# A change to a kernel

A Trainium2 kernel in Tile for eight cores. Each change is traced through the code before it is run; then its result is given, and at the end why.

## The inputs

From the reference program:

~~~python
D_MODEL = 1024
BATCH = 1
SEQ = 512
DEPTH = 2
GRID_W = 64
GLA_HEADS = 4
GLA_DK = 64
GLA_DV = 128
GLA_RANK = 16
GLA_TAU = 16.0
GLA_CHUNK = 64
NA_HEADS = 8
NA_DH = 64
WIN_H = 8
WIN_W = 16
Q_BLOCK_W = 16
K_BLOCK_W = 32
N_EXPERTS = 32
N_GROUPS = 4
EXPERTS_PER_GROUP = N_EXPERTS // N_GROUPS
TOP_K = 2
D_EXPERT = 512
MOE_BLOCK = 128
GLA_QK_W = GLA_HEADS * GLA_DK
GLA_V_W = GLA_HEADS * GLA_DV
NA_W = NA_HEADS * NA_DH
MIX_W = GLA_V_W + NA_W
IN_W = 2 * GLA_QK_W + 2 * GLA_V_W + 2 * GLA_RANK + 3 * NA_W
EPS = 1e-6
NEG = -1e30
kernel_name = "hybrid_gla_natten_grouped_moe_encoder"
_drawn_inputs = setup_float32
def setup_float32(seed: int = 0) -> dict:
    key = jax.random.key(0)
    ks = jax.random.split(key, 20)
    nrm = lambda k, s: jax.random.normal(k, s, jnp.float32)
    D = D_MODEL
    return {
        "x": nrm(ks[0], (BATCH, SEQ, D)),
        "c": nrm(ks[1], (BATCH, D)),
        "w_ada": nrm(ks[2], (DEPTH, D, 6 * D)) * (0.5 * D ** -0.5),
        "b_ada": nrm(ks[3], (DEPTH, 6 * D)) * 0.02,
        "attn_norm": 1.0 + 0.05 * nrm(ks[4], (DEPTH, D)),
        "ffn_norm": 1.0 + 0.05 * nrm(ks[5], (DEPTH, D)),
        "w_in": nrm(ks[6], (DEPTH, D, IN_W)) * D ** -0.5,
        "gla_gate_w": nrm(ks[7], (DEPTH, 2, GLA_RANK, GLA_QK_W)) * GLA_RANK ** -0.5,
        "gla_gate_b": 0.1 * nrm(ks[8], (DEPTH, 2, GLA_QK_W)),
        "gla_out_norm": 1.0 + 0.05 * nrm(ks[9], (DEPTH, GLA_DV)),
        "na_q_norm": 1.0 + 0.05 * nrm(ks[10], (DEPTH, NA_DH)),
        "na_k_norm": 1.0 + 0.05 * nrm(ks[11], (DEPTH, NA_DH)),
        "na_rpb": 0.02 * nrm(ks[12], (DEPTH, NA_HEADS, 2 * WIN_H - 1, 2 * WIN_W - 1)),
        "w_out": nrm(ks[13], (DEPTH, MIX_W, D)) * MIX_W ** -0.5,
        "router_w": nrm(ks[14], (D, N_EXPERTS)) * D ** -0.5,
        "router_b": 0.01 * nrm(ks[15], (N_EXPERTS,)),
        "w1": nrm(ks[16], (DEPTH, N_EXPERTS, D, D_EXPERT)) * D ** -0.5,
        "w3": nrm(ks[17], (DEPTH, N_EXPERTS, D, D_EXPERT)) * D ** -0.5,
        "w2": nrm(ks[18], (DEPTH, N_EXPERTS, D_EXPERT, D)) * D_EXPERT ** -0.5,
    }
def setup_float32(seed=0):
    import zlib
    import numpy as np
    out = dict(_drawn_inputs(seed))
    spreads = {}
    factors = {'na_q_norm': 8.0, 'na_k_norm': 4.388, 'na_rpb': 8.0}
    for name, (base, spread) in spreads.items():
        noise = np.random.default_rng([zlib.crc32(name.encode()), seed]).standard_normal(out[name].shape)
        drawn = base * np.exp(spread * noise) if base else spread * noise
        out[name] = __import__('jax').numpy.asarray(drawn.astype(out[name].dtype))
    for name, factor in factors.items():
        out[name] = (out[name] * factor).astype(out[name].dtype)
    return out
def setup_inputs():
    return {k: jnp.asarray(v).astype(jnp.bfloat16) for k, v in setup_float32(0).items()}
~~~

## The kernel

This version passes the check below. Parts that the changes do not touch are left out, as marked.

~~~python
import numpy as np
import ml_dtypes
import concourse.bass as bass
from concourse import mybir
F32 = mybir.dt.float32
BF = mybir.dt.bfloat16
U16 = mybir.dt.uint16
FP = mybir.dt.float16
ACTF = mybir.ActivationFunctionType
ALU = mybir.AluOpType
AX = mybir.AxisListType
RG = [list(range(8))]
C = 64
I32 = mybir.dt.int32
EPS = 1e-6
NEG = -1e30
BLK = [0, 8, 24, 32]
def input_shard_spec():
    eight = ("core_a", "core_b", "hbm")
    return {
        "gla_gate_w": (None, None, None, ("core_a", "core_b")),
        "gla_gate_b": (None, None, ("core_a", "core_b")),
        "na_rpb": (None, eight, None, None),
        "w1": (None, eight, None, None),
        "w3": (None, eight, None, None),
        "w2": (None, eight, None, None),
    }
# ... lines 28 to 39 left out
    same = (a // 64) == (b // 64)
# ... lines 41 to 65 left out
DUMP = None
def kernel(tc, ins, outs):
# ... lines 68 to 72 left out
    with st:
        EN = mybir.EngineType
        st.enter_context(tc.manual_schedule(engines={EN.PE, EN.Activation, EN.DVE, EN.SP, EN.Pool}))
# ... lines 76 to 78 left out
        sb = st.enter_context(tc.sbuf_pool(name="sb", bufs=1))
        ps = st.enter_context(tc.psum_pool(name="ps", bufs=7))
        pw = st.enter_context(tc.psum_pool(name="pw", bufs=1))
        def T(shape, dt=F32, tag=None, bufs=None, name=None):
            return sb.tile(list(shape), dt, tag=tag or name, name=name or tag, bufs=bufs)
        def PS(name="b", dt=F32):
            return ps.tile([128, 512 if dt == F32 else 1024], dt, tag="b", name=name)
        def dump(nm, ap):
            if DUMP is not None and nm in DUMP:
                dd = nc.dram_tensor("d_" + nm, list(ap.shape), ap.dtype)
                sp.dma_start(out=dd[tuple(slice(None) for _ in ap.shape)], in_=ap)
        def mm(out, lhsT, rhs, start, stop, **kw):
            return pe.matmul(out, lhsT, rhs, start=start, stop=stop, skip_group_check=True, **kw)
        wmz = T([128, 512], BF, name="wmz")
        dve.memset(wmz[:], 0.0)
        wps = pw.tile([128, 512], F32, name="wps")
        def warm(n):
            for _ in range(n):
                mm(wps[:], wmz[:, 0:128], wmz[:], True, True)
# ... lines 98 to 102 left out
        def CC(k):
            return cst[:, coff[k][0]:coff[k][1]]
        ident, ones = CC("ident"), CC("ones")
        def gate(dma, on):
            tc.add_manual_dep(dma.ins, on.ins.name, mybir.DependencyInfo(mybir.DependencyClass.Sync, mybir.DependencyReason.DATA), reason="load order")
        pend = []
        def ld(out, in_):
            d = sp.dma_start(out=out, in_=in_)
            while pend:
                gate(d, pend.pop())
            return d
        def after(inst):
            pend[:] = [inst]
        zt = T([16, 64], BF, name="zt")
        pool.memset(zt[:], 0.0)
        rpb = [nc.dram_tensor(f"rpbpad{l}", [16, 64], BF) for l in range(2)]
# ... lines 119 to 121 left out
        def load_wada(l, part):
            n, off = ((256, 0), (512, 2048))[part]
            w = T([128, 8, n], BF, tag=f"wada{part}")
            src = ins["w_ada"][l].rearrange("(p k) c -> p k c", p=128)
            for h in range(2 + 2 * part):
                q = 4 - 2 * part
                ld(w[:, q * h:q * h + q], src[:, q * h:q * h + q, bass.ds(pid * n + off, n)])
            return w
# ... lines 130 to 142 left out
        def load_win_b(l, w):
            src = ins["w_in"][l].rearrange("(k p) c -> p k c", p=128)
            hg = (pid // 2) * 64
            w["fm"] = T([128, 8, 4, 128], BF, tag="wfm")
            ld(w["fm"][:, :, 2, 0:64], src[:, :, bass.ds(pid * 64 + 1568, 64)])
            ld(w["fm"][:, :, 2, 64:128], src[:, :, bass.ds(pid * 64 + 2080, 64)])
            ld(w["fm"][:, :, 3, 0:64], src[:, :, bass.ds(pid * 64 + 1024, 64)])
            ld(w["fm"][:, :, 3, 64:128], src[:, :, bass.ds(pid * 64 + 2592, 64)])
            ld(w["zv"][:, :, 128:192], src[:, :, bass.ds(pid * 64 + 512, 64)])
            ld(w["zv"][:, :, 192:256], src[:, :, bass.ds(hg + 256, 64)])
            ld(w["fm"][:, :, 0, 0:64], src[:, :, bass.ds(hg, 64)])
        def dup_win(w):
            for h in range(2):
                pool.tensor_copy(w["fm"][:, :, 1, 64 * h:64 * h + 64], w["zv"][:, :, 192:256])
            pool.tensor_copy(w["fm"][:, :, 0, 64:128], w["fm"][:, :, 0, 0:64])
        def load_wout(l):
            big = T([128, 4, 4, 1024], BF, tag="w2b", name="wout")
            w = big[:, 0:2].rearrange("p a k c -> p (a k) c")
            for h in range(2):
                src = ins["w_out"][l, h * 512:(h + 1) * 512].rearrange("(s p) c -> p s c", p=64)
                for g in range(4):
                    ld(w[h * 64:h * 64 + 64, 2 * g:2 * g + 2], src[:, 2 * g:2 * g + 2])
            return w
        def load_mats(l, ws, *which):
            for e, i in which:
                nm = ("w1", "w3", "w2")[i]
                n = (8, 8, 4)[i]
                if nm not in ws:
                    ws[nm] = T([128, 4, n, 4096 // n], BF, tag=nm + "b", name=nm)
                src = ins[nm][l, e].rearrange("(k p) c -> p k c", p=128)
                for h in range(4):
                    q = n // 4
                    ld(ws[nm][:, e, q * h:q * h + q], src[:, q * h:q * h + q])
# ... lines 176 to 192 left out
        def bcast(out, in_, **kw):
            with tc.collective(replica_groups=RG, shared_outs=[out], sems=1) as cc:
                (r,) = cc.sems
                inc = cc.remote_dma_broadcast_einops(out, in_, remote_sem=r, **kw)
                cc.wait_inc(r, inc, acquire=[out])
# ... lines 198 to 204 left out
        for t in range(4):
            junk = T([128, 1024], BF, tag="f2", bufs=8, name="junk")
            if t % 2 == 0:
                act.activation(junk[:], xtok[:, t], ACTF.Square, accum_out=ss4[:, t:t + 1])
            else:
                dve.scalar_tensor_tensor(junk[:], xtok[:, t], 1.0, xtok[:, t], ALU.mult, ALU.mult, accum_out=ss4[:, t:t + 1])
        ce = T([128, 8], F32, name="ce")
        act.activation(ce[:], cT[:], ACTF.Exp, scale=-1.0)
        dve.tensor_scalar(ce[:], ce[:], 1.0, None, ALU.add)
        dve.reciprocal(ce[:], ce[:])
        cact = T([128, 8], FP, name="cact")
        dve.tensor_tensor(cact[:], ce[:], cT[:], ALU.mult)
        rs4 = T([128, 4], F32, name="rs4")
        rsqrt(nc, act, rs4[:], ss4[:], 1.0 / 1024, EPS)
        xn = T([128, 4, 1024], FP, tag="g8", bufs=4, name="xn")
        for t in range(4):
            dve.tensor_scalar(xn[:, t], xtok[:, t], rs4[:, t:t + 1], None, ALU.mult)
# ... lines 222 to 224 left out
        def hp_group(k2):
            hp = PS("hp", FP)
            for k in (2 * k2, 2 * k2 + 1):
                for t in range(4):
                    o = (k % 2) * 512 + t * 128
                    pe.transpose(hp[:, o:o + 128], xn[:, t, k * 128:(k + 1) * 128], idh[:])
                hps.append(hp[:, (k % 2) * 512:(k % 2) * 512 + 512])
        def mod_send(m):
            bcast(m[1][:], m[0][:], repeat="R p j -> S p R j")
        def mod_mv(l, w, part, go=True):
# ... lines 235 to 240 left out
            i_ = dve.tensor_copy(ms[:], mp[:, 0:n])
            mod = T([128, 8, n], F32, tag=f"mod{part}", bufs=2)
            if not go:
                return (ms, mod), i_
            mod_send((ms, mod))
            return mod, i_
        def mod_post(l, part, mod):
            n = (2, 4)[part]
            mv = mod[:].rearrange("p r j -> p (r j)")
            o = 48 * l + 16 * part
            dve.tensor_tensor(mv, mv, bcol[:, o:o + 8 * n], ALU.add)
            return mv
        def mod_a(l, mod):
            mv = mod_post(l, 0, mod)
            s1 = T([128, 8], F32, tag="s1", bufs=2)
            dve.scalar_tensor_tensor(s1[:], mv[:, 8:16], 1.0, vcol[:, 8 * l:8 * l + 8], ALU.add, ALU.mult)
            return dict(sh1=mv[:, 0:8], s1=s1)
        def mod_b(l, mod, d):
            mv = mod_post(l, 1, mod)
            d.update(g1=mv[:, 0:8], sh2=mv[:, 8:16], sc2=mv[:, 16:24], g2=mv[:, 24:32])
        def mod_c(l, d):
            s2 = T([128, 8], F32, tag="s2", bufs=2)
            dve.scalar_tensor_tensor(s2[:], d["sc2"], 1.0, vcol[:, 16 + 8 * l:24 + 8 * l], ALU.add, ALU.mult)
            wr = T([128, 8, 32], F32, tag="wr", bufs=2)
            pool.tensor_tensor(wr[:], rw32[:], s2[:].unsqueeze(2).to_broadcast([128, 8, 32]), ALU.mult)
            cp = PS("cp")
            for k in range(8):
                mm(cp[0:64, 0:32], d["sh2"][:, k:k + 1].to_broadcast([128, 64]), rw32[:, k, :], k == 0, k == 7)
            cvec = T([64, 32], F32, tag="cvec", bufs=2)
            dve.tensor_copy(cvec[:], cp[0:64, 0:32])
            d["s2"], d["wr"], d["cvec"] = s2, wr, cvec
        def prep_wz(w, l_, mid=lambda: None):
# ... lines 273 to 275 left out
            mid()
            lt = T([32, 8, 128], BF, tag="f2", bufs=8, name="lt")
            act.copy(lt[:], tp[0:32, :].rearrange("p (k c) -> p k c", k=8))
            for h in range(2):
# ... lines 280 to 282 left out
                if h == 0 or l_ == 1:
                    act.copy(w["zv"][:, 4 * h:4 * h + 4, 0:128], zp[:].rearrange("p (k c) -> p k c", k=4))
                else:
                    dve.tensor_copy(w["zv"][:, 4:8, 0:128], zp[:].rearrange("p (k c) -> p k c", k=4))
        mda, ia = mod_mv(0, wada0, 0)
# ... lines 288 to 302 left out
        for l in range(2):
            ld(rpb[l][0:15, 16:47], ins["na_rpb"][l, 0])
        xo_tok = T([64, 1024], BF, tag="f2", bufs=8, name="xo_tok")
        nam = T([128, 768], BF, tag="f2", bufs=8, name="nam")
        ld(nam[:], namd[:, :])
        ld(xo_tok[:], ins["x"][0, bass.ds(pid * 64, 64), :])
# ... lines 309 to 313 left out
        for l in range(2):
            bt = T([128, 8, 64], BF, tag="h1", bufs=10, name="biasT")
            for b in range(2):
                base = rpb[l][0:1, 8 * b:8 * b + 1]
                src = bass.AP(base.tensor, base.offset, [[64, 8], [1, 8], [1, 512]])
                ld(bt[64 * b:64 * b + 64].rearrange("p a c -> p (a c)"), src)
            biasT.append(bt)
        wadab0 = load_wada(0, 1)
        wout0 = load_wout(0)
        moe0 = {}
        load_mats(0, moe0, (0, 0), (0, 1), (1, 0), (1, 1))
        hT = T([128, 8, 512], FP, tag="g8", bufs=4, name="hT")
        for k in range(8):
            if k in (0, 1, 7):
                act.activation(hT[:, k, :], hps[k], ACTF.Identity, bias=mod0["sh1"][:, k:k + 1], scale=mod0["s1"][:, k:k + 1])
            else:
                dve.tensor_scalar(hT[:, k, :], hps[k], mod0["s1"][:, k:k + 1], mod0["sh1"][:, k:k + 1], ALU.mult, ALU.add)
        dup_win(win0)
        rw32 = T([128, 8, 32], F32, name="rw32")
        rbb = T([64, 32], F32, name="rbb")
        xT0 = T([128, 8, 64], F32, tag="xT", bufs=2)
        for l in range(2):
            b2 = T([128, 3, 256], BF, name=f"biasM{l}")
            for ty in range(3):
                pool.tensor_tensor(b2[:, ty].rearrange("p (b k c) -> p k b c", b=4, k=8),
                                   biasT[l][:, :, [16, 8, 0][ty]:[16, 8, 0][ty] + 32].rearrange("p k (b c) -> p k b c", b=4),
                                   nam[:].rearrange("p (a k b c) -> p a k b c", a=3, k=8, b=4)[:, ty], ALU.add)
            biasT[l] = b2
        pool.tensor_copy(rw32[:], rwb[:])
        md = {}
        def gap0():
            warm(3)
            mod_b(0, md["b0"], mod0)
            xp = PS("xp", BF)
            for k in range(8):
                pe.transpose(xp[:, k * 64:(k + 1) * 64], xo_tok[:, k * 128:(k + 1) * 128], ident[0:64, 0:64])
            act.copy(xT0[:], xp[:, 0:512].rearrange("p (k t) -> p k t", k=8))
            rbp = PS("rbp")
            mm(rbp[0:64, 0:32], ones[0:1, 0:64], rbrow[:], True, True)
            dve.tensor_copy(rbb[:], rbp[0:64, 0:32])
            mod_c(0, mod0)
            warm(1)
        def mid0():
            md["b0"], _ = mod_mv(0, wadab0, 1)
        def gap1():
            warm(3)
            mod_b(1, md["b1"][1], mod1)
            mod_c(1, mod1)
            warm(4)
        def mixer(l, hT, w, bt, gap, hook, mid, hook2):
            def fm(i):
                o = PS("fm")
                for k in ((0, 2, 1, 3, 4, 5, 7, 6) if l == 0 and i == 2 else range(8)):
                    rhs = hT[:, k, :]
                    if i >= 2:
                        rhs = rhs.rearrange("p (r b c) -> p b r c", r=8, b=8)
                    mm(o[:], w["fm"][:, k, i, :], rhs, k == 0, k == (6 if l == 0 and i == 2 else 7))
                return o
            nap = fm(2)
# ... lines 373 to 375 left out
            for t in range(4):
                o = zv[t // 2][:, (t % 2) * 256:(t % 2) * 256 + 256]
                for k in range(8):
                    mm(o, hT[:, k, t * 128:(t + 1) * 128], w["zv"][:, k, :], k == 0, False)
                mm(o[:, 0:128], ones[0:1, 0:128], w["gb"][:], False, True)
            msp = PS("msp")
            mm(msp[:], CC("bd64"), sq[:], True, True)
            za = T([128, 512], F32, tag="f2", bufs=8, name="za")
            zh = [z[:].rearrange("p (t c) -> p t c", t=2)[:, :, 0:128] for z in zv]
            vh = [z[:].rearrange("p (t c) -> p t c", t=2)[:, :, 128:256].rearrange("p t (a c) -> p t a c", a=2) for z in zv]
            la = T([128, 4, 128], BF, tag="h1", bufs=10, name="la")
            for h in range(2):
                act.activation(za[:, 256 * h:256 * h + 256].rearrange("p (t c) -> p t c", t=2), zh[h], ACTF.Abs)
            act.activation(za[:], za[:], ACTF.Exp, scale=-1.0)
            act.activation(za[:], za[:], ACTF.Ln, bias=1.0)
            for h in range(2):
                dve.scalar_tensor_tensor(la[:, 2 * h:2 * h + 2], zh[h], 0.0,
                                         za[:, 256 * h:256 * h + 256].rearrange("p (t c) -> p t c", t=2), ALU.min, ALU.subtract)
            rsn = T([128, 512], F32, tag="f2", bufs=8, name="rsn")
            rsqrt(nc, act, rsn[:], msp[:], 1.0, EPS)
            qp = fm(0)
# ... lines 397 to 417 left out
            for h in range(2):
                act.copy(vk[:, 2 * h:2 * h + 2], vh[h])
            ea = T([128, 512], F32, tag="f2", bufs=8, name="ea")
            eb = T([128, 512], F32, tag="f2", bufs=8, name="eb")
            act.activation(ea[:], bfm[:], ACTF.Exp)
            act.activation(eb[:], bfm[:], ACTF.Exp, scale=-1.0)
            kh = T([128, 4, 2, 64], BF, tag="h1", bufs=10, name="kh")
            dve.tensor_tensor(kh[:], ek[:], vk[:, :, 1:2, :].to_broadcast([128, 4, 2, 64]), ALU.mult)
            nmax = T([128, 4], F32, tag="nmax")
            nsum = T([128, 4], F32, tag="nsum")
            P = T([128, 4, 256], FP, tag="f2", bufs=8, name="Pna")
            nas = []
            for h in range(2):
                sp_ = PS("nas")
                nas.append(sp_)
                for j in range(2):
                    n = 2 * h + j
                    mm(sp_[:, j * 256:(j + 1) * 256], CC("anti"), bt[:, [0, 1, 1, 2][n]], j == 0, False)
                for j in range(2):
                    n = 2 * h + j
                    mm(sp_[:, j * 256:(j + 1) * 256], qT[:, n * 128:(n + 1) * 128], kT[:, BLK[n] * 8:BLK[n] * 8 + 256], False, True)
            up = PS("up")
            upv = up[:, 0:256].rearrange("p (s c) -> p s c", s=4)
# ... lines 441 to 451 left out
            U = T([128, 3, 64], F32, tag="U")
# ... lines 453 to 457 left out
            for n in range(4):
                dve.tensor_scalar(P[:, n], P[:, n], nsum[:, n:n + 1], None, ALU.mult)
            dve.scalar_tensor_tensor(U[:, 1], U[:, 0], sce[:, 1, 0:1], U[:, 1], ALU.mult, ALU.add)
            dve.scalar_tensor_tensor(U[:, 2], U[:, 1], sce[:, 2, 0:1], U[:, 2], ALU.mult, ALU.add)
            for s_ in range(1, 4):
                dve.tensor_scalar(Sc[0:64, s_, :], U[0:64, s_ - 1, :], sce[0:64, s_, 1:2], None, ALU.mult)
# ... lines 464 to 478 left out
            act.copy(vT[64:128, :], ggp[64:128, :])
            ge = T([64, 512], F32, tag="f2", bufs=8, name="ge")
            act.activation(ge[:], ggp[0:64, :], ACTF.Exp, scale=-1.0)
            act.activation(ge[:], ge[:], ACTF.Ln, bias=1.0)
            act.activation(ge[:], ge[:], ACTF.Exp, scale=-1.0)
            vnp = PS("vnp", FP)
            for i in range(7):
                pe.transpose(vnp[:, i * 64:(i + 1) * 64], vT[64:128, i * 64:i * 64 + 128], idh[64:128, 64:128])
            PT = T([128, 8, 128], FP, tag="f2", bufs=8, name="PTna")
# ... lines 488 to 493 left out
            for c in range(4):
                cs = slice(c * 128, (c + 1) * 128)
                mm(og[0:64, cs], vk[:, c, 0, :], sT[:, c, :], True, False)
                mm(og[0:64, cs], Sc[:, c, :], qd[:, cs], False, True)
            for n in range(4):
                for h in range(2):
# ... lines 500 to 506 left out
            hook2(i_s)
            recv = T([128, 8, 128], BF, tag="f2", bufs=8, name="recv")
            bcast(recv[:], send[:], rearrange="R p S f -> S p R f")
            gap()
            return recv
        def attn_out(l, recv, xT, mod, wout):
            rv = recv[0:64].rearrange("p (h a) f -> p h a f", a=2)
            sqr = T([64, 4, 2, 64], BF, tag="h1", bufs=10, name="sqr")
# ... lines 515 to 528 left out
            for g, h in ((0, 0), (0, 1), (1, 0), (1, 1)):
# ... lines 530 to 532 left out
                if g == 1:
                    for m in range(4):
                        k = 4 * h + m
                        dve.scalar_tensor_tensor(x1[:, k], ops[h][:, m * 64:(m + 1) * 64], mod["g1"][:, k:k + 1], xT[:, k], ALU.mult, ALU.add)
                    hs = slice(4 * h, 4 * h + 4)
                    act.activation(sq[:, hs], x1[:, hs], ACTF.Square)
            return x1, sq
        def ssum(sq, tok):
# ... lines 541 to 546 left out
            r = T([128, 65], F32, tag="rsd")
            n = 65 if tok else 64
            if tok:
                act.activation(r[:, 0:64], p[:, 0:64], ACTF.Ln, scale=1.0 / 1024, bias=EPS)
                act.activation(r[0:64, 64:65], p[0:64, 64:65], ACTF.Ln, scale=1.0 / 1024, bias=EPS)
                act.activation(r[0:64, 64:65], r[0:64, 64:65], ACTF.Exp, scale=-0.5)
                act.activation(r[:, 0:64], r[:, 0:64], ACTF.Exp, scale=-0.5)
            else:
                rsqrt(nc, act, r[:, 0:64], p[:, 0:64], 1.0 / 1024, EPS)
            return r
        def moe(l, x1, sq1, mod, ws, last, hook, mida, midb, mide, late, lasth):
# ... lines 558 to 560 left out
            for h in range(2):
                for k in range(4 * h, 4 * h + 4):
                    mm(lp[0:64, 0:32], x1[:, k, :], mod["wr"][:, k, :], k == 0, k == 7)
                for k in range(4 * h, 4 * h + 4):
                    mm(p2[0:64, 0:1], sq1[:, k, :], ones[:, 0:1], k == 0, k == 7)
                for k in range(4 * h, 4 * h + 4):
                    mm(p[:, 0:64], ones, sq1[:, k, :], k == 0, k == 7)
            r = T([128, 65], F32, tag="rsd")
            act.activation(r[0:64, 64:65], p2[0:64, 0:1], ACTF.Ln, scale=1.0 / 1024, bias=EPS)
            act.activation(r[0:64, 64:65], r[0:64, 64:65], ACTF.Exp, scale=-0.5)
            act.activation(r[:, 0:64], p[:, 0:64], ACTF.Ln, scale=1.0 / 1024, bias=EPS)
            act.activation(r[:, 0:64], r[:, 0:64], ACTF.Exp, scale=-0.5)
            t = T([128, 8, 64], F32, tag="f2", bufs=8, name="wot")
            bc = lambda ap, a, b: ap[:, a:b].unsqueeze(2).to_broadcast([128, b - a, 64])
            rb = lambda a, b: r[:, 0:64].unsqueeze(1).to_broadcast([128, b - a, 64])
            pool.tensor_tensor(t[:, 5:8], x1[:, 5:8], bc(mod["s2"], 5, 8), ALU.mult)
            lg = T([64, 32], F32, tag="lg")
            dve.scalar_tensor_tensor(lg[:], lp[0:64, 0:32], r[0:64, 64:65], mod["cvec"][:], ALU.mult, ALU.add)
            act.activation(lg[:], lg[:], ACTF.Exp, scale=-1.0)
            h2 = T([128, 8, 64], FP, tag="h1", bufs=10, name="h2own")
            dve.tensor_tensor(t[:, 0:5], x1[:, 0:5], rb(0, 5), ALU.mult)
            for k in (3, 4):
                act.activation(h2[:, k], t[:, k], ACTF.Identity, bias=mod["sh2"][:, k:k + 1], scale=mod["s2"][:, k:k + 1])
            dve.tensor_tensor(t[:, 0:3], t[:, 0:3], bc(mod["s2"], 0, 3), ALU.mult)
            dve.tensor_tensor(h2[:, 0:3], t[:, 0:3], bc(mod["sh2"], 0, 3), ALU.add)
            pool.tensor_tensor(t[:, 5:8], t[:, 5:8], rb(5, 8), ALU.mult)
            pool.tensor_tensor(h2[:, 5:8], t[:, 5:8], bc(mod["sh2"], 5, 8), ALU.add)
            g4 = lambda ap: ap.rearrange("p (g e) -> p g e", g=4)
            dve.tensor_scalar(lg[:], lg[:], 1.0, None, ALU.add)
            dve.reciprocal(lg[:], lg[:])
            sel = T([64, 4, 8], F32, tag="sel")
            dve.tensor_tensor(sel[:], g4(lg[:]), g4(rbb[:]), ALU.add)
            m8 = T([64, 4, 8], F32, tag="m8")
            for g in range(4):
                dve.max(m8[:, g], sel[:, g])
            gs = T([64, 4], F32, tag="gs")
            gm = T([64, 1], F32, tag="gm")
            dve.tensor_tensor(gs[:], m8[:, :, 0], m8[:, :, 1], ALU.add)
            dve.tensor_reduce(gm[:], gs[:], AX.X, ALU.max)
            dve.tensor_scalar(gs[:], gs[:], gm[:], 1e30, ALU.is_lt, ALU.mult)
            dve.tensor_tensor(gs[:], gs[:], m8[:, :, 1], ALU.add)
            mk = T([64, 4, 8], F32, tag="mk")
            dve.tensor_tensor(mk[:], sel[:], gs[:].unsqueeze(2).to_broadcast([64, 4, 8]), ALU.is_ge)
# ... lines 604 to 606 left out
            G = T([128, 32], BF, tag="G")
# ... lines 608 to 616 left out
            act.copy(ht[:], tp[:, 0:512])
            h2a = T([128, 8, 512], FP, tag="g8", bufs=4, name="h2all")
            with tc.collective(replica_groups=RG, shared_outs=[Gr[:], h2a[:]], sems=3) as cc:
                ra, rb, rc = cc.sems
                ib = cc.remote_dma_broadcast_einops(h2a[:, :, 0:256], ht[:, 0:256], remote_sem=rb, repeat="R p f -> S p R f")
# ... lines 622 to 630 left out
            rk = PS("rk")
            mm(rk[:, 0:32], CC("btri"), msk[:], True, False)
            for d in range(1, 8):
                mm(rk[:, 4 * d:32], CC("bones"), msk[:, 0:32 - 4 * d], False, d == 7)
            for R in range(8):
                mm(rk[:, 64:68], CC("bones"), msk[:, 4 * R:4 * R + 4], False, R == 7)
            r1 = T([128, 32, 2], FP, tag="r1")
            dve.scalar_tensor_tensor(r1[:], rk[:, 0:32].unsqueeze(2).to_broadcast([128, 32, 2]), 1.0,
                                     msk[:].unsqueeze(2).to_broadcast([128, 32, 2]), ALU.add, ALU.mult)
            P = T([128, 8, 4, C], BF, tag="g8", bufs=4, name="P")
            iov = CC("iota").rearrange("p (c b) -> p c b", b=2).unsqueeze(1)
            def onehot(q):
                pq = P[:, 2 * q:2 * q + 2].rearrange("p r e (c b) -> p (r e) c b", b=2)
                dve.tensor_tensor(pq, iov[:, :, 0:C // 2].to_broadcast([128, 8, C // 2, 2]),
                                  r1[:, 8 * q:8 * q + 8, :].unsqueeze(2).to_broadcast([128, 8, C // 2, 2]), ALU.is_equal)
# ... lines 646 to 649 left out
            hix = T([128, 2], F32, tag="hix")
            hii = T([128, 2], I32, tag="hii")
            ovr = T([128, 4], F32, tag="ovr")
            r4 = T([128, 8, 2], BF, tag="r4")
# ... lines 654 to 656 left out
            hbc = hot[:].unsqueeze(1)
            dve.scalar_tensor_tensor(cnt[:], CC("i04"), 0.125, rk[:, 64:68], ALU.mult, ALU.add)
            onehot(1)
            dve.tensor_reduce(cmx[:], cnt[:], AX.X, ALU.max)
# ... lines 661 to 663 left out
            dve.tensor_tensor(r4e[:], r1[:].rearrange("p (r e) b -> p r b e", e=4), hbc.unsqueeze(1).to_broadcast([128, 8, 2, 4]), ALU.mult)
            dve.tensor_reduce(r4[:], r4e[:], AX.X, ALU.add)
            P4 = T([128, 8, C], BF, tag="h1", bufs=10, name="P4")
            dve.tensor_tensor(P4[:].rearrange("p r (c b) -> p r c b", b=2), iov[:, :, C // 2:C].to_broadcast([128, 8, C // 2, 2]),
                              r4[:].unsqueeze(2).to_broadcast([128, 8, C // 2, 2]), ALU.is_equal)
            dve.scalar_tensor_tensor(r4e[:, 0, 0, :], hot[:], 1.0, CC("i04"), ALU.mult, ALU.mult, accum_out=hix[:, 0:1])
            dve.scalar_tensor_tensor(ovr[:], hot[:], -float(C), cnt[:], ALU.mult, ALU.add)
            dve.tensor_reduce(hix[:, 1:2], ovr[:], AX.X, ALU.max)
            dve.tensor_copy(hii[:], hix[:])
            midb()
            PG = T([64, 32, C], BF, tag="g8", bufs=4, name="PG")
            PG4 = T([64, 8, C], BF, tag="h1", bufs=10, name="PG4")
            pool.tensor_tensor(PG[:], P[0:64].rearrange("p r e c -> p (r e) c"),
                               Gr[0:64].rearrange("p r e -> p (r e)").unsqueeze(2).to_broadcast([64, 32, C]), ALU.mult)
            pool.tensor_tensor(g4e[:], Gr[0:64], hot[0:64].unsqueeze(1).to_broadcast([64, 8, 4]), ALU.mult)
            PT = T([128, 3, 512], BF, tag="PT")
            def ptrans():
                for ti in range(2):
                    tp = PS("ptt", BF)
                    for R in range(8):
                        pe.transpose(tp[:, R * 64:R * 64 + 64], PG[:, 4 * R + 2 * ti:4 * R + 2 * ti + 2, :].rearrange("p e c -> p (e c)"), ident[0:64, 0:64])
                    (dve.tensor_copy, act.copy)[ti](PT[:, ti], tp[:, 0:512])
            def ptrans4():
                tp = PS("ptt", BF)
                for R in range(8):
                    pe.transpose(tp[0:64, R * 64:R * 64 + 64], PG4[:, R, :], ident[0:64, 0:64])
                act.copy(PT[0:64, 2], tp[0:64, 0:512])
            XT = T([128, 8, 4 * C], FP, tag="g8", bufs=4, name="XT")
            for g in range(2):
                A, B = PS("gA"), PS("gB")
                for i in range(2):
                    j = 2 * g + i
                    for R in range(8):
                        mm(A[:, 256 * i:256 * i + 256], h2a[0:64, R, j * 128:(j + 1) * 128], P[0:64, R].rearrange("p e c -> p (e c)"), R == 0, R == 7)
                        mm(B[:, 256 * i:256 * i + 256], h2a[64:128, R, j * 128:(j + 1) * 128], P[64:128, R].rearrange("p e c -> p (e c)"), R == 0, R == 7)
                act.copy(XT[:, 2 * g:2 * g + 2], A[:].rearrange("p (i c) -> p i c", i=2))
                dve.tensor_copy(XT[:, 2 * g + 4:2 * g + 6], B[:].rearrange("p (i c) -> p i c", i=2))
            dve.tensor_reduce(g4[:], g4e[:], AX.X, ALU.add)
            pool.tensor_tensor(PG4[:], P4[0:64], g4[:].unsqueeze(2).to_broadcast([64, 8, C]), ALU.mult)
            XT4 = T([128, 8, C], FP, tag="h1", bufs=10, name="XT4")
            A, B = PS("gA"), PS("gB")
            for j in range(4):
                for R in range(8):
                    mm(A[:, C * j:C * j + C], h2a[0:64, R, j * 128:(j + 1) * 128], P4[0:64, R], R == 0, R == 7)
                    mm(B[:, C * j:C * j + C], h2a[64:128, R, j * 128:(j + 1) * 128], P4[64:128, R], R == 0, R == 7)
            act.copy(XT4[:, 0:4], A[:, 0:4 * C].rearrange("p (i c) -> p i c", i=4))
            dve.tensor_copy(XT4[:, 4:8], B[:, 0:4 * C].rearrange("p (i c) -> p i c", i=4))
            def silu(h1, h3, n, p, sg=None, hm=None):
                if sg is None:
                    sg = T([128, 512], F32, tag="f2", bufs=8, name="sg")
                    hm = T([128, 512], BF, tag="h1", bufs=10, name="hm")
                sv = sg[0:p, 0:n]
                act.activation(sv, h1, ACTF.Exp, scale=-1.0)
                act.activation(sv, sv, ACTF.Ln, bias=1.0)
                act.activation(sv, sv, ACTF.Exp, scale=-1.0)
                dve.tensor_tensor(sv, sv, h1, ALU.mult)
                dve.tensor_tensor(hm[0:p, 0:n], sv, h3, ALU.mult)
                return hm
            def extra_passes(OV, w1, w3, w2):
                b1, b2 = PS("xa"), PS("xb")
                tp = PS("xt", FP)
                tq = PS("xq", BF)
                Px = T([128, 8, C], BF, tag="h1", bufs=10, name="Px")
                PGx = T([64, 8, C], BF, tag="h1", bufs=10, name="PGx")
                Xx = T([128, 8, C], FP, tag="h1", bufs=10, name="Xx")
                PTx = T([64, 512], BF, tag="h1", bufs=10, name="PTx")
                hm = T([128, 512], BF, tag="h1", bufs=10, name="hmx")
                hTx = T([128, 4, C], BF, tag="h1", bufs=10, name="hTx")
                X = T([64, 1024], FP, tag="f2", bufs=8, name="X")
                yx = T([64, 1024], BF, tag="f2", bufs=8, name="yx")
                sg = T([128, 512], F32, tag="f2", bufs=8, name="sgx")
                rkf = T([128, 32], F32, tag="rkf")
                rkx = T([128, 32], F32, tag="rkx")
                lim = T([128, 4], F32, tag="lim")
                lmx = T([128, 1], F32, tag="lmx")
                lmi = T([128, 1], I32, tag="lmi")
                re = lambda t: t[:].rearrange("p (r e) -> p r e", e=4)
                dve.tensor_copy(rkf[:], r1[:, :, 0])
                dve.tensor_scalar(rkx[:], rkf[:], C + 0.5, None, ALU.is_gt)
                dve.tensor_tensor(re(rkx), re(rkx), hot[:].unsqueeze(1).to_broadcast([128, 8, 4]), ALU.mult)
                dve.scalar_tensor_tensor(rkx[:], rkf[:], 2 * C + 0.5, rkx[:], ALU.is_lt, ALU.mult)
                dve.tensor_scalar(rkx[:], rkx[:], -1.0, 1.0, ALU.mult, ALU.add)
                dve.tensor_tensor(rkf[:], rkf[:], rkx[:], ALU.mult)
                dve.tensor_scalar(lim[:], ovr[:], C + 0.5, None, ALU.is_gt)
                dve.tensor_tensor(lim[:], lim[:], cnt[:], ALU.mult)
                dve.tensor_reduce(lmx[:], lim[:], AX.X, ALU.max)
                dve.tensor_copy(lmi[:], lmx[:])
                dve.memset(OV[:], 0.0)
                top = nc.values_load(lmi[0:1, 0:1], min_val=0, max_val=512)
                with tc.For_i(C, top, C):
                    dve.tensor_scalar(rkf[:], rkf[:], -float(C), None, ALU.add)
                    with tc.For_i(0, 4, 1) as e:
                        one = lambda ap: ap.rearrange("p a c -> p (a c)")
                        dve.tensor_tensor(Px[:], CC("iota")[:, 0:C].unsqueeze(1).to_broadcast([128, 8, C]),
                                          re(rkf)[:, :, bass.ds(e, 1)].to_broadcast([128, 8, C]), ALU.is_equal)
                        dve.tensor_tensor(PGx[:], Px[0:64], Gr[0:64, :, bass.ds(e, 1)].to_broadcast([64, 8, C]), ALU.mult)
                        for h, b in ((0, b1), (1, b2)):
                            for R in range(8):
                                mm(b[0:64, :], Px[64 * h:64 * h + 64, R, :], h2a[64 * h:64 * h + 64, R, :], R == 0, R == 7)
                            act.copy(X[:, 512 * h:512 * h + 512], b[0:64, :])
                        for k in range(8):
                            pe.transpose(tp[:, C * k:C * k + C], X[:, 128 * k:128 * k + 128], idh[0:64, 0:64])
                        act.copy(Xx[:], tp[:, 0:8 * C].rearrange("p (k c) -> p k c", k=8))
                        for R in range(8):
                            pe.transpose(tq[0:64, R * 64:R * 64 + 64], PGx[:, R, :], ident[0:64, 0:64])
                        act.copy(PTx[:], tq[0:64, 0:512])
                        for w, b in ((w1, b1), (w3, b2)):
                            for k in range(8):
                                mm(b[0:64, :], Xx[:, k, :], one(w[:, bass.ds(e, 1), k, :]), k == 0, k == 7)
                        silu(b1[0:64, :], b2[0:64, :], 512, 64, sg, hm)
                        for m in range(4):
                            pe.transpose(tq[:, C * m:C * m + C], hm[0:64, m * 128:(m + 1) * 128], ident[0:64, 0:64])
                        act.copy(hTx[:], tq[:, 0:4 * C].rearrange("p (m c) -> p m c", m=4))
                        for nh, b in ((0, b1), (1, b2)):
                            for m in range(4):
                                mm(b[0:64, :], hTx[:, m, :], one(w2[:, bass.ds(e, 1), m, nh * 512:(nh + 1) * 512]), m == 0, m == 3)
                            act.copy(yx[:, nh * 512:(nh + 1) * 512], b[0:64, :])
                        for k in range(8):
                            b = (b1, b2)[k % 2]
                            mm(b[:], yx[:, k * 128:(k + 1) * 128], PTx[:], True, True)
                            dve.scalar_tensor_tensor(OV[:, k, :], b[:], mod["g2"][:, k:k + 1], OV[:, k, :], ALU.mult, ALU.add)
            hms = [None] * 4
            w1, w3, w2 = ws["w1"], ws["w3"], ws["w2"]
            hv = nc.values_load(hii[0:1, 0:1], engines=(mybir.EngineType.PE,), min_val=0, max_val=3)
            OV = T([128, 8, 512], BF, tag="g8", bufs=4, name="OV")
            nov = nc.values_load(hii[0:1, 1:2], min_val=0, max_val=512)
            with tc.If(nov > C, preferred_fallthrough_block=False):
                extra_passes(OV, w1, w3, w2)
            y = T([128, 2, 1024], BF, tag="g8", bufs=4, name="y")
            y4 = T([64, 1024], BF, tag="f2", bufs=8, name="y4")
            def g1(e):
                h1, h3 = PS("h1"), PS("h3")
                for w, h in ((w1, h1), (w3, h3)):
                    for m in range(4):
                        for k in range(8):
                            mm(h[:, m * C:(m + 1) * C], w[:, e, k, m * 128:(m + 1) * 128], XT[:, k, e * C:(e + 1) * C], k == 0, k == 7)
                hms[e] = silu(h1[:, 0:4 * C], h3[:, 0:4 * C], 4 * C, 128)
            def g1x():
                h1, h3 = PS("h1"), PS("h3")
                for w, h in ((w1, h1), (w3, h3)):
                    for k in range(8):
                        mm(h[0:64, :], XT4[:, k, :], w[:, bass.ds(hv, 1), k, :].rearrange("p a c -> p (a c)"), k == 0, k == 7)
                return silu(h1[0:64, :], h3[0:64, :], 512, 64)
            def trx(hm4):
                tp = PS("hmt", BF)
                for m in range(4):
                    pe.transpose(tp[:, C * m:C * m + C], hm4[0:64, m * 128:(m + 1) * 128], ident[0:64, 0:64])
                hT4 = T([128, 4, C], BF, tag="h1", bufs=10, name="hT4")
                dve.tensor_copy(hT4[:], tp[:, 0:4 * C].rearrange("p (m c) -> p m c", m=4))
                return hT4
            def g2(p):
                for nh in range(2):
                    yp = PS("yp")
                    for m in range(4):
                        for i in range(2):
                            mm(yp[64 * i:64 * i + 64, :], hms[2 * p + i][:, m * C:(m + 1) * C], w2[:, 2 * p + i, m, nh * 512:(nh + 1) * 512], m == 0, m == 3)
                    (act.copy if nh == 0 else dve.tensor_copy)(y[:, p, nh * 512:(nh + 1) * 512], yp[:])
            def g2x(hT4):
                for nh in range(2):
                    yp = PS("yp")
                    for m in range(4):
                        mm(yp[0:64, :], hT4[:, m, :], w2[:, bass.ds(hv, 1), m, nh * 512:(nh + 1) * 512].rearrange("p a c -> p (a c)"), m == 0, m == 3)
                    (act.copy if nh == 0 else dve.tensor_copy)(y4[:, nh * 512:(nh + 1) * 512], yp[0:64, :])
            for e in range(4):
                g1(e)
            hm4 = g1x()
            ptrans()
            ptrans4()
            mide()
            g2(0)
            hT4 = trx(hm4)
            g2(1)
            g2x(hT4)
            cbs = {}
            def comb(k, es):
                if k not in cbs:
                    cbs[k] = PS("cb")
                for e in es:
                    if e < 2:
                        mm(cbs[k][:], y[:, e, k * 128:(k + 1) * 128], PT[:, e, :], e == 0, False)
                    else:
                        mm(cbs[k][:], y4[:, k * 128:(k + 1) * 128], PT[0:64, 2, :], False, True)
            late()
            for k in range(4):
                comb(k, range(2))
            x2 = T([128, 8, 64], BF if last else F32, tag="h1" if last else "xT", bufs=10 if last else 2, name="x2")
            sq2 = None if last else T([128, 8, 64], BF, tag="h1", bufs=10, name="sqo")
            Ys = T([128, 4096], BF, tag="g8", bufs=4, name="Ys")
            YR = T([128, 4096], BF, tag="g8", bufs=4, name="YR")
            nv = nc.values_load(hii[0:1, 1:2], engines=(mybir.EngineType.DVE,), min_val=0, max_val=512)
            PCS = ((0, 4), (4, 6), (6, 8))
            for a, b in PCS:
                reg = Ys[:, a * 512:b * 512].rearrange("p (s k t) -> p s k t", s=8, t=64)
                for k in range(a, b):
                    if k >= 4:
                        comb(k, range(2))
                for k in range(a, b):
                    comb(k, [2])
                for k in range(a, b):
                    src = cbs[k][:].rearrange("p (s t) -> p s t", s=8)
                    sc = mod["g2"][:, k:k + 1]
                    if k % 2 == 0:
                        act.activation(reg[:, :, k - a, :], src, ACTF.Copy, scale=sc)
                    else:
                        dve.tensor_scalar(reg[:, :, k - a, :], src, sc, None, ALU.mult)
                with tc.If(nv > C, preferred_fallthrough_block=False):
                    dve.tensor_tensor(reg, reg, OV[:, a:b, :].rearrange("p k (s t) -> p s k t", s=8), ALU.add)
                bcast(YR[:, a * 512:b * 512].rearrange("p (r f) -> p r f", r=8), Ys[:, a * 512:b * 512].rearrange("p (s f) -> p s f", s=8),
                      rearrange="R p S f -> S p R f")
            lasth()
            for a, b in PCS:
                hs = slice(a, b)
                yp = PS("ysum")
                n = (b - a) * 64
                for R in range(8):
                    mm(yp[:, 0:n], ident, YR[:, a * 512 + R * n:a * 512 + R * n + n], R == 0, R == 7)
                dve.tensor_tensor(x2[:, hs], yp[:, 0:n].rearrange("p (m t) -> p m t", t=64), x1[:, hs], ALU.add)
                if not last:
                    act.activation(sq2[:, hs], x2[:, hs], ACTF.Square)
                else:
                    tp = PS("xop", BF)
                    for k in range(b - a):
                        pe.transpose(tp[0:64, k * 128:(k + 1) * 128], x2[:, a + k, :], ident)
                    xo = T([64, 512], BF, tag="h1", bufs=10, name="xo")
                    act.copy(xo[:, 0:2 * n], tp[0:64, 0:2 * n])
                    fin = T([64, 8, 512], BF, tag="g8", bufs=4, name="fin")
                    fv = fin[:].rearrange("p r f -> p (r f)")[:, 0:16 * n].rearrange("p (r f) -> p r f", r=8)
                    bcast(fv, xo[:, 0:2 * n], repeat="R p f -> S p R f")
                    sp.dma_start(out=outs[0][0].rearrange("(r t) f -> t r f", r=8)[:, :, a * 128:b * 128], in_=fv)
            return x2, sq2
        win1 = {}
        st1 = {}
        def hk0(i_):
            pass
        def hk1(i_):
            after(i_)
            win1.update(load_win_a(1))
            load_mats(0, moe0, (2, 0), (2, 1), (3, 0))
            st1["wada"] = load_wada(1, 0)
        def hk2(i_):
            after(i_)
            load_mats(0, moe0, (3, 1), (0, 2), (1, 2), (2, 2), (3, 2))
            st1["wadab"] = load_wada(1, 1)
            load_win_b(1, win1)
        def mida0():
            def f():
                md["a1"], _ = mod_mv(1, st1["wada"], 0, False)
            prep_wz(win1, 1, f)
        def midb0():
            warm(2)
        def mide0():
            mod_send(md["a1"])
        def late1():
            mod1.update(mod_a(1, md["a1"][1]))
            md["b1"], _ = mod_mv(1, st1["wadab"], 1, False)
        def lasth0():
            mod_send(md["b1"])
# ... lines 921 to 923 left out
        dump("x1", x1[:])
        x2, sq2 = moe(0, x1, sq1, mod0, moe0, False, hk2, mida0, midb0, mide0, late1, lasth0)
        dump("x2", x2[:])
        u1 = T([128, 8, 64], F32, tag="f2", bufs=8, name="u1")
        for h in range(2):
            hs = slice(4 * h, 4 * h + 4)
            (pool, dve)[h].tensor_tensor(u1[:, hs], x2[:, hs], mod1["s1"][:, hs].unsqueeze(2).to_broadcast([128, 4, 64]), ALU.mult)
        r = ssum(sq2, False)
        ho = T([128, 8, 64], FP, tag="h1", bufs=10, name="h2own")
        bck = lambda ap, a, b: ap[:, a:b].unsqueeze(2).to_broadcast([128, b - a, 64])
        bcr = lambda a, b: r[:, 0:64].unsqueeze(1).to_broadcast([128, b - a, 64])
        for eng, a, b in ((dve, 0, 5), (pool, 5, 8)):
            eng.tensor_tensor(u1[:, a:b], u1[:, a:b], bcr(a, b), ALU.mult)
            eng.tensor_tensor(ho[:, a:b], u1[:, a:b], bck(mod1["sh1"], a, b), ALU.add)
        warm(14)
        hT1 = T([128, 8, 512], FP, tag="g8", bufs=4, name="hT")
        hv = hT1[:].rearrange("p k (r t) -> p k r t", r=8)
        with tc.collective(replica_groups=RG, shared_outs=[hT1[:]], sems=2) as cc:
            ra, rb = cc.sems
            ia = cc.remote_dma_broadcast_einops(hv[:, 0:4], ho[:, 0:4], remote_sem=ra, repeat="R p k t -> S p k R t")
# ... lines 944 to 948 left out
        def hk3(i_):
            after(i_)
            st1["wout"] = load_wout(1)
            load_mats(1, moe1, (0, 0), (0, 1), (1, 0), (1, 1))
        def hk4(i_):
            after(i_)
            load_mats(1, moe1, (2, 0), (2, 1), (3, 0))
        def hk5(i_):
            after(i_)
            load_mats(1, moe1, (3, 1), (0, 2), (1, 2), (2, 2), (3, 2))
# ... lines 959 to 961 left out
        moe(1, x3, sq3, mod1, moe1, True, hk5, lambda: warm(10), lambda: warm(2), lambda: None, lambda: None, lambda: None)
def rsqrt(nc, act, out, in_, scale, eps):
    act.activation(out, in_, ACTF.Ln, scale=scale, bias=eps)
    act.activation(out, out, ACTF.Exp, scale=-0.5)
~~~

## The check

Each version is built for the chip and then run in the instruction-level simulator with its race detector on. The run must end, and the outputs must be finite and agree with the reference within bounds. A version can fail by a data race, a semaphore race, a deadlock, NaN or inf, wrong values, a read of memory that it has not written, or a refusal by the build. The simulator fills memory that was never written with NaN and refuses most reads of bytes that still belong to an earlier tile. Tile gives a tile its slot at its first write; tiles of one tag take their slots in the order in which the code first writes them, while other ready work may be reordered; a deadlock over slots is found when the kernel is built. The race detector takes semaphore waits and drains, with what follows from them, as order. Queue order serves between TensorE's matmuls and transposes, except in the row-tile case below; on another engine it does not order a compute instruction's write after an earlier compute instruction's read, whatever the distance. It also counts as data races, when nothing orders them, two engines on one PSUM bank and 32-partition quadrant, reads included; two matmuls from different row tiles of one tiling mode into one bank and quadrant; and two Pool instructions in which different Q7 cores both read or both write the same 16 partitions, the cores being counted from each operand's start partition. A wait on an engine's compute instruction covers its earlier compute instructions. Most reads of SBUF or PSUM bytes last written under another tensor's name are refused, padding included.

## Change 1, to the kernel above

~~~diff
--- before.py
+++ after.py
@@ -727,8 +727,8 @@
                 PGx = T([64, 8, C], BF, tag="h1", bufs=10, name="PGx")
                 Xx = T([128, 8, C], FP, tag="h1", bufs=10, name="Xx")
                 PTx = T([64, 512], BF, tag="h1", bufs=10, name="PTx")
-                hm = T([128, 512], BF, tag="h1", bufs=10, name="hmx")
-                hTx = T([128, 4, C], BF, tag="h1", bufs=10, name="hTx")
+                hm = T([128, 512], BF, tag="f2", bufs=8, name="hmx")
+                hTx = T([128, 4, C], BF, tag="f2", bufs=8, name="hTx")
                 X = T([64, 1024], FP, tag="f2", bufs=8, name="X")
                 yx = T([64, 1024], BF, tag="f2", bufs=8, name="yx")
                 sg = T([128, 512], F32, tag="f2", bufs=8, name="sgx")
@@ -748,7 +748,6 @@
                 dve.tensor_tensor(lim[:], lim[:], cnt[:], ALU.mult)
                 dve.tensor_reduce(lmx[:], lim[:], AX.X, ALU.max)
                 dve.tensor_copy(lmi[:], lmx[:])
-                dve.memset(OV[:], 0.0)
                 top = nc.values_load(lmi[0:1, 0:1], min_val=0, max_val=512)
                 with tc.For_i(C, top, C):
                     dve.tensor_scalar(rkf[:], rkf[:], -float(C), None, ALU.add)
@@ -785,12 +784,6 @@
             hms = [None] * 4
             w1, w3, w2 = ws["w1"], ws["w3"], ws["w2"]
             hv = nc.values_load(hii[0:1, 0:1], engines=(mybir.EngineType.PE,), min_val=0, max_val=3)
-            OV = T([128, 8, 512], BF, tag="g8", bufs=4, name="OV")
-            nov = nc.values_load(hii[0:1, 1:2], min_val=0, max_val=512)
-            with tc.If(nov > C, preferred_fallthrough_block=False):
-                extra_passes(OV, w1, w3, w2)
-            y = T([128, 2, 1024], BF, tag="g8", bufs=4, name="y")
-            y4 = T([64, 1024], BF, tag="f2", bufs=8, name="y4")
             def g1(e):
                 h1, h3 = PS("h1"), PS("h3")
                 for w, h in ((w1, h1), (w3, h3)):
@@ -827,6 +820,13 @@
             for e in range(4):
                 g1(e)
             hm4 = g1x()
+            OV = T([128, 8, 512], BF, tag="g8", bufs=4, name="OV")
+            pool.memset(OV[:], 0.0)
+            nov = nc.values_load(hii[0:1, 1:2], min_val=0, max_val=512)
+            with tc.If(nov > C, preferred_fallthrough_block=False):
+                extra_passes(OV, w1, w3, w2)
+            y = T([128, 2, 1024], BF, tag="g8", bufs=4, name="y")
+            y4 = T([64, 1024], BF, tag="f2", bufs=8, name="y4")
             ptrans()
             ptrans4()
             mide()
@@ -844,30 +844,19 @@
                     else:
                         mm(cbs[k][:], y4[:, k * 128:(k + 1) * 128], PT[0:64, 2, :], False, True)
             late()
-            for k in range(4):
-                comb(k, range(2))
+            comb(0, range(2))
+            comb(1, range(2))
             x2 = T([128, 8, 64], BF if last else F32, tag="h1" if last else "xT", bufs=10 if last else 2, name="x2")
             sq2 = None if last else T([128, 8, 64], BF, tag="h1", bufs=10, name="sqo")
             Ys = T([128, 4096], BF, tag="g8", bufs=4, name="Ys")
             YR = T([128, 4096], BF, tag="g8", bufs=4, name="YR")
-            nv = nc.values_load(hii[0:1, 1:2], engines=(mybir.EngineType.DVE,), min_val=0, max_val=512)
             PCS = ((0, 4), (4, 6), (6, 8))
             for a, b in PCS:
                 reg = Ys[:, a * 512:b * 512].rearrange("p (s k t) -> p s k t", s=8, t=64)
                 for k in range(a, b):
-                    if k >= 4:
-                        comb(k, range(2))
-                for k in range(a, b):
-                    comb(k, [2])
-                for k in range(a, b):
-                    src = cbs[k][:].rearrange("p (s t) -> p s t", s=8)
-                    sc = mod["g2"][:, k:k + 1]
-                    if k % 2 == 0:
-                        act.activation(reg[:, :, k - a, :], src, ACTF.Copy, scale=sc)
-                    else:
-                        dve.tensor_scalar(reg[:, :, k - a, :], src, sc, None, ALU.mult)
-                with tc.If(nv > C, preferred_fallthrough_block=False):
-                    dve.tensor_tensor(reg, reg, OV[:, a:b, :].rearrange("p k (s t) -> p s k t", s=8), ALU.add)
+                    comb(k, [2] if k < 2 else range(3))
+                    dve.scalar_tensor_tensor(reg[:, :, k - a, :], cbs[k][:].rearrange("p (s t) -> p s t", s=8), mod["g2"][:, k:k + 1],
+                                             OV[:, k, :].rearrange("p (s t) -> p s t", s=8), ALU.mult, ALU.add)
                 bcast(YR[:, a * 512:b * 512].rearrange("p (r f) -> p r f", r=8), Ys[:, a * 512:b * 512].rearrange("p (s f) -> p s f", s=8),
                       rearrange="R p S f -> S p R f")
             lasth()
~~~

### Trace

Step 1. The hunks in order.
- Hunk 1: `hmx` and `hTx` in `extra_passes` go from tag `h1` (10 slots) to `f2` (8 slots).
- Hunk 2: `dve.memset(OV[:], 0.0)` inside the branch is removed.
- Hunk 3: `OV`, `nov`, the `If`, and the calls for `y` and `y4` are removed from before `g1`.
- Hunk 4: they return after `hm4 = g1x()`, with an unconditional `pool.memset(OV[:], 0.0)`. Tags `g8` and `f2`, four PSUM tiles and register `nov` are involved.
- Hunk 5: only `comb(0)` and `comb(1)` run ahead instead of four. The `nv` load and the three `If` blocks are removed. One `dve.scalar_tensor_tensor` per k writes `reg` from `cbs[k]`, `g2` and `OV`.

Step 2. Does `h1` still hold everything at the moved branch? Live across it are `hms[0..3]`, read later in `g2`, giving 4 slots. `hm4`, read in `trx`, makes 5. `PG4`, read in `ptrans4`, which now follows, makes 6. `P4` was last read by the `XT4` gathers and the `PG4` multiply, and `XT4` by `g1x`, both earlier. `h2own` is finished. Inside the branch `Px`, `PGx`, `Xx` and `PTx` take 4 more, so the count is 10 of 10. With `hmx` and `hTx` left in `h1` it would have been 12, so hunk 1 is needed and just enough. `x1` stays live, but its tag stands in a left-out line. An fp32 `[128, 8, 64]` tile is 2048 bytes, while every printed `h1` tile is 1024 bytes; no printed line puts it in `h1`.

Step 3. Does `f2` hold the branch? `X`, `yx`, `sgx`, `hmx` and `hTx` make 5. The `sg` tiles of `g1` and `g1x` are last read by the second multiply of `silu`, earlier in program order. `wot` ended with `h2`, and `lt` with `prep_wz`. `y4` is first written in `g2x`, after the branch. Five of eight fit. Sizes: `hmx` and `hTx` are 1024 bytes in slots of at least 2048, so the tag does not grow.

Step 4. Tag `g8`, 4 slots, order of first writes: `h2all`, `P`, `PG`, `XT`, then `OV`. At the Pool memset, `h2all` is needed by the branch and `PG` by `ptrans`. `P` was last read by the gather matmuls and the `PG` multiply, and `XT` by `g1(3)`. At least `P`'s slot can be released without anything that comes after the memset, so no cycle arises. The first write of `y` in `g2(0)` takes a slot released by `P`, `XT`, `h2all` or `PG`. `Ys` and `YR` then make `OV`, `y`, `Ys`, `YR`: exactly 4, with the older four finished. In the last layer `fin` is first written after the final read of `OV` and `y`, both complete by the third piece. The next layer's `hT` likewise finds them free.

Step 5. Is `OV` written under its own name before every read? The Pool memset covers all 8*512 bf16 elements on 128 partitions and stands outside the `If`. With the branch not taken, the combine adds 0. With it taken, each trip runs `OV[:, k, :] = b * g2 + OV` from zero. The removed DVE memset was the only initialiser; its replacement precedes the branch. Pool to DVE is a tracked dependency on tile `OV`, in the branch and in the combine alike, and Tile emits the wait.

Step 6. Pool neighbours: the memset follows the `PG`, `g4e` and `PG4` multiplies. All operands start at partition 0, so core k covers the same 16 partitions in each. If `OV` takes the slot of `P`, the memset overwrites bytes that Pool and PE read; the release of `P` depends on all of its accessors. That closes the write-after-read.

Step 7. What else does the branch read after its move? `r1`, `hot`, `cnt`, `ovr`, `Gr` and `h2a` are not rewritten by `g1` or `g1x`. `w1`, `w3` and `w2` are the loaded weights, first awaited by their users. `hii` feeds both `hv` and `nov`, and nothing rewrites it between. The `OV` passed to `extra_passes` is defined before the call, `y` and `y4` before `g2`. Nothing in `g1` or `g1x` uses any of the three.

Step 8. PSUM at the branch: `xa`, `xb`, `xt`, `xq` need 4 of 7 banks. The `h1`/`h3` tiles of `g1` and `g1x` have all their readers in `silu`, already issued. `ptrans` tiles come afterwards. Engines working in one bank in the branch are ordered by the tile dependencies as written; the bodies are unchanged.

Step 9. The combine by hand. k=0 and k=1: `comb(k, range(2))` has e=0 with start True and e=1 accumulating; the piece then adds `[2]` with stop. k=2: `range(3)` gives start, add, add with stop, in one new bank. k=7 is the same in piece (6,8). Each k gets three contributions once. Banks: `cbs[0]`, `cbs[1]`, then one per k; the eighth `PS` reuses a bank whose only reader is the DVE instruction of an earlier k. That instruction waits only for matmuls issued earlier, so there is no cycle. `late()` still stands before this, and its bank has its `tensor_copy` reader.

Step 10. Is the new DVE instruction legal? in0 is `cbs[k]` viewed [128,8,64] in PSUM, and in1 is `OV[:, k, :]` viewed [128,8,64] in SBUF. The Trainium skill's PSUM page allows at most one tensor input from PSUM; here it is one. The scalar `g2[:, k:k+1]` is fp32 [128,1] in SBUF, the output bf16 SBUF [128,8,64]. Only one tensor input is in SBUF, so the two-quadrant hang form does not occur.

Step 11. Values: before, `Ys` = bf16(g2*c), then bf16 of the sum with `OV`. Now the sum is formed in fp32 and rounded once. For non-overflow tokens the result is g2*c + 0. Layout `p (s k t)` with index k-a is unchanged.

Step 12. Waits lost with the removed code: ScalarE no longer writes `Ys`, and the DVE `If` disappears. Each `bcast` now depends on DVE writes only, through the tile `Ys`. The second piece writes columns 2048 to 3071, disjoint from the first send's 0 to 2047.

Step 13. Nothing found fails. The riskiest place is `h1` at exactly 10 of 10, closed by `hmx` and `hTx` carrying tag `f2`; a left-out line giving `x1` that tag would turn it into a slot deadlock. The riskiest new access is the combine's read of `OV` when the branch is skipped, closed by `pool.memset(OV[:], 0.0)` outside the `If`. The forecast is a pass.

Verdict before the run: it passes the check (chance of passing: 83 in 100).

### Result

The version passed the check.

## Why change 1 passed

A near version deadlocked:

~~~text
concourse.bass_interp.DeadlockException: Deadlock detected!
Tile Px_1511 (needed by I-1506, BassTileConditionalBlock from kernel.py::826) is waiting for a slot of tag 'h1' of pool 'sb' (bufs=10); only 6 of that tag's slots are held (by PG4_1015, hm_1240, hm_1313, hm_1386, hm_1459, hm_1484), but this control-flow block can't start until as many are free as its body uses.
If the tiles on a line above must be live at the same time, raise bufs= for their tag or give some of them another tag.
Core 0, ins I-1667, InstMatmult from kernel.py::684 deadlocked waiting for instruction I-1506, BassTileConditionalBlock from kernel.py::826 to start in instruction I-1667
[cut]
~~~

From that version to this one:

~~~diff
--- before.py
+++ after.py
@@ -728,6 +728,6 @@
                 Xx = T([128, 8, C], FP, tag="h1", bufs=10, name="Xx")
                 PTx = T([64, 512], BF, tag="h1", bufs=10, name="PTx")
-                hm = T([128, 512], BF, tag="h1", bufs=10, name="hmx")
-                hTx = T([128, 4, C], BF, tag="h1", bufs=10, name="hTx")
+                hm = T([128, 512], BF, tag="f2", bufs=8, name="hmx")
+                hTx = T([128, 4, C], BF, tag="f2", bufs=8, name="hTx")
                 X = T([64, 1024], FP, tag="f2", bufs=8, name="X")
                 yx = T([64, 1024], BF, tag="f2", bufs=8, name="yx")
~~~

The place that could most easily break is tag `h1` at the moved branch. `extra_passes` now runs after `hm4 = g1x()`, while six `h1` tiles still have later readers: `PG4` (read in `ptrans4`), the four `hms` (read in `g2`) and `hm4` (read in `trx`). The branch body first writes `Px`, `PGx`, `Xx` and `PTx` in the same tag. That makes 6 + 4 = 10, which `bufs=10` just holds.

The line that keeps it right is `hm = T([128, 512], BF, tag="f2", bufs=8, name="hmx")`, with its twin for `hTx`. In the near version these two carried `tag="h1"`, so the body needed 6 where 4 were free. Its message names exactly `PG4_1015` and five `hm_` tiles as holders. It also gives the deciding rule: the control-flow block "can't start until as many are free as its body uses". The tiles' printed readers follow the block, so the slots were not freed.

In `f2` the body uses `X`, `yx`, `sgx`, `hmx` and `hTx`, five of eight, and the `sg` tiles of `silu` have had their last read by then.

The other new dependence, the unconditional read of `OV` in the combine, is covered by `pool.memset(OV[:], 0.0)`, which stands outside the `If`.

On a chip. No chip run of this version is shown, and a pass in the simulator leaves that open.

The trace in hindsight. Step 2 decided it: 6 live tiles plus 4 in the branch is 10 of 10, and 12 with the old tags. The near version's message confirms the six holders by name. Step 3 closed the other side, five of eight in `f2`.

Step 9 is false in "That instruction waits only for matmuls issued earlier": the combine also reads `OV`, so it depends on the Pool memset and on the branch, and its first write needs a slot for `Ys`. All of these come earlier in the code, so its conclusion of no cycle stands.

Two sizes are also false. Step 3 gives `hTx` 1024 bytes, but a bf16 `[128, 4, C]` tile with C = 64 is 512 bytes per partition. For the same reason step 2 is wrong that every printed `h1` tile is 1024 bytes: `hT4` is 512, as was `hTx` before the change. Neither slip touches the slot counts, and `f2` still does not grow.

The doubt in steps 2 and 13, that a left-out line might give `x1` the tag `h1`, is settled: the message lists 6 holders and `x1` is not among them. Steps 9 and 12 rest partly on how unseen waits are emitted, which the pass bears out in the simulator.

To carry over: when a conditional block is moved past code whose results are read after it, count for each pool tag the tiles that already hold slots and are still used in or after the block plus the tiles its body first writes, since here the block starts only when slots are free for the tiles its body first writes.
